# A change to a kernel

A Trainium2 kernel in Tile. Each change is traced through the code before it is run; then its result is given, and at the end why.

## The inputs

From the reference program:

~~~python
D_MODEL = 1024
BATCH = 1
SEQ = 1024
DEPTH = 1
CHUNK = 64
HEAD_DIM = 64
M_HEADS = 4
R_HEADS = 6
W_HEADS = 6
M_WIDTH = M_HEADS * HEAD_DIM
R_WIDTH = R_HEADS * HEAD_DIM
W_WIDTH = W_HEADS * HEAD_DIM
MIX_WIDTH = M_WIDTH + R_WIDTH + W_WIDTH
CONV_WIDTH = 4
W_LORA = 64
A_LORA = 64
G_LORA = 128
D_FF = -(-8 * D_MODEL // (3 * 256)) * 256
M_COLS = 4 * M_WIDTH + 2 * M_HEADS
R_COLS = 4 * R_WIDTH
W_COLS = 3 * W_WIDTH + W_LORA + A_LORA + G_LORA
P_COLS = M_COLS + R_COLS + W_COLS
RMS_EPS = 1e-6
HEAD_LN_EPS = 1e-5
RWKV_LN_EPS = 64e-5
ROPE_BASE = 10000.0
M_INIT = -1e30
kernel_name = "hybrid_mlstm_retention_rwkv7_trunk"
_first_inputs = setup_inputs
_narrow_inputs = setup_inputs
~~~

The reference program's inputs, by name, type and shape:

~~~text
x: float32 [1, 1024, 1024]
w_in: float32 [1, 1024, 3976]
ln1_g: float32 [1, 1024]
ln2_g: float32 [1, 1024]
lnf_g: float32 [1024]
m_conv: float32 [1, 4, 512]
m_b_i: float32 [1, 4]
m_b_f: float32 [1, 4]
m_ln_g: float32 [1, 256]
rw_mu: float32 [1, 1408]
rw_w0: float32 [1, 384]
rw_w_up: float32 [1, 64, 384]
rw_a0: float32 [1, 384]
rw_a_up: float32 [1, 64, 384]
rw_g_up: float32 [1, 128, 384]
rw_k_k: float32 [1, 384]
rw_k_a: float32 [1, 384]
rw_r_k: float32 [1, 384]
rw_ln_g: float32 [1, 384]
rw_ln_b: float32 [1, 384]
w_out: float32 [1, 1024, 1024]
w_gate: float32 [1, 1024, 2816]
w_up: float32 [1, 1024, 2816]
w_down: float32 [1, 2816, 1024]
~~~

## The kernel

This version passes the check below. Parts that the changes do not touch are left out, as marked.

~~~python
# ... lines 1 to 5 stand in the diff
import concourse.tile as tile
from concourse import mybir
from concourse._compat import with_exitstack
F32 = mybir.dt.float32
F32R = mybir.dt.float32r
AF = mybir.ActivationFunctionType
ALU = mybir.AluOpType
AX = mybir.AxisListType
PSUM = bass.MemoryType.PSUM
DRAM = bass.MemoryType.DRAM
P = 128
T = 1024
D = 1024
HF = 512
KT = 8
# ... lines 21 to 27 left out
VEC = {}
# ... lines 29 to 36 left out
CST = {}
_n = 0
for _name, _w in (
    ("ident", 128), ("bones", 128), ("ind", 2), ("mask_k", 64), ("mask_r", 64), ("reset", 128), ("causal", 128), ("center", 128),
# ... lines 41 to 46 left out
def trunk_kernel(ctx: ExitStack, tc: tile.TileContext, a: dict, out: bass.AP):
    nc = tc.nc
    V, S, G, PE, SY = nc.vector, nc.scalar, nc.gpsimd, nc.tensor, nc.sync
    const = ctx.enter_context(tc.tile_pool(name="const", bufs=1))
    act = ctx.enter_context(tc.tile_pool(name="act", bufs=4))
    dram = ctx.enter_context(tc.tile_pool(name="dram", bufs=1, space=DRAM))
    WRAW, WHL = 3, 4
# ... lines 54 to 64 left out
    vec = const.tile([P, NVEC], F32, name="vec")
    SY.dma_start(out=vec, in_=a["vec"])
    def vc(name, i=0):
        lo = VEC[name][0] + i
        return vec[:, lo:lo + 1]
    def cc(name):
        lo, hi = CST[name]
        return cst[:, lo:hi]
    def split_hi(hi, src, scale=1.0):
        S.activation(hi, src, AF.Copy, scale=scale)
    def split_lo(lo, src, hi, eng=None):
        (eng or V).tensor_tensor(lo, src, hi.bitcast(F32), ALU.subtract)
# ... lines 77 to 80 left out
        SY.dma_start(out=raw, in_=src)
        return raw
    def w_split(raw, eng=None):
        hi, lo = (w_tile(*raw.shape[1:], n, F32R, WHL) for n in ("whi", "wlo"))
        split_hi(hi, raw)
        split_lo(lo, raw, hi, eng)
        return [(hi[:, j, :], lo[:, j, :]) for j in range(hi.shape[1])]
# ... lines 88 to 90 left out
        return split_parts([w_part(src[:, k:k + 4]) for k in (0, 4)], eng)
    def three(ps, w, xh, xl, ks=range(KT)):
        for k in ks:
# ... lines 94 to 101 stand in the diff
        live = [[0.0, None, g] for g in gens + sharing]
        holder = None
        while live:
            ready = [math.inf if (holder and s is not holder and s[2] in sharing) else
# ... lines 106 to 112 stand in the diff
                live.remove(s)
            elif isinstance(got, str):
                s[0], s[1] = clock[0], got
            else:
                clock[0] += got[0]
                s[0], s[1] = clock[0] + got[1], None
# ... lines 119 to 125 stand in the diff
            for j, s in enumerate(acc):
                PE.matmul(ps[:, t:t + 1], lhsT=s[:, t * P:(t + 1) * P], rhs=ones1, start=(j == 0), stop=(j == len(acc) - 1))
        ms = pool.tile([P, KT], F32, name="ms", tag=f"ms{tag}")
        V.tensor_scalar(ms[:, :ntt], ps[:, :ntt], 1.0 / D, RMS_EPS, ALU.mult, ALU.add)
        G.tensor_tensor(dst[:, :ntt], ms[:, :ntt], neghalf[:, :ntt], ALU.pow)
    def rms_expand(ps, rstd, t0, n):
        for t in range(n):
            PE.matmul(ps[:, t * P:(t + 1) * P], lhsT=rstd[:, t0 + t:t0 + t + 1].broadcast_to([P, P]),
                      rhs=ident, start=True, stop=True)
    two = (0, 1)
    ym_dram = [dram.tile([HF, 256], F32, name=f"ym_dram{h}", tag=f"ym_dram{h}") for h in two]
    yw_dram = [dram.tile([2, P, HF], F32, name=f"yw_dram{h}", tag=f"yw_dram{h}") for h in two]
    gate_dram = [dram.tile([6, P, HF], F32, name=f"gate_dram{h}", tag=f"gate_dram{h}") for h in two]
    add_dram = [dram.tile([3, P, HF], F32, name=f"add_dram{h}", tag=f"add_dram{h}") for h in two]
    mqk_dram = [dram.tile([4, P, HF], F32, name=f"mqk_dram{h}", tag=f"mqk_dram{h}") for h in two]
    v_dram = [dram.tile([HF, 2048], F32, name=f"v_dram{h}", tag=f"v_dram{h}") for h in two]
    GT = const.tile([P, 2, KT, 4], F32, name="GT")
    rstd = const.tile([P, KT], F32, name="rstd_x")
    rdec = const.tile([P, KT, 6], F32, name="rdec")
    rhalf = const.tile([P, KT], F32, name="rhalf")
    RS = const.tile([P, T], F32, name="RS")
    def rows_of(q):
        return slice(q * 64, (q + 1) * 64)
    big = ctx.enter_context(tc.tile_pool(name="big", bufs=2))
    ph1 = ctx.enter_context(ExitStack())
# ... lines 151 to 158 stand in the diff
            return t[:, 0:HF]
        n = int(np.prod(shape[1:]))
        v = t[:shape[0], 0:n]
# ... lines 162 to 166 left out
    xh, xl = zip(*([act.tile([P, KT, HF], F32R, name="act", tag="act") for _ in two] for _ in two))
    raw = [big.tile([P, KT, HF], F32, name="x_raw", tag="E") for _ in two]
    cst = const.tile([P, NCST], F32, name="cst")
    def load_x(h, k, n=2):
        SY.dma_start(out=raw[h][:, k:k + n], in_=a["xT"][:, k:k + n, h * HF:(h + 1) * HF])
# ... lines 172 to 180 left out
    SY.dma_start(out=cst, in_=a["cst"])
    first += [w_cm(2), [sb.tile([P, KT, P], F32, name="first_w", tag="kb")]]
    SY.dma_start(out=first[2][0], in_=a["w_cm"][5])
    for k in (0, 2, 4, 6):
        load_x(1, k)
    ident = cc("ident")
    neghalf = const.tile([P, 16], F32, name="neghalf")
    G.memset(neghalf, -0.5)
    ones1 = const.tile([P, 1], F32, name="ones1")
    S.activation(ones1, neghalf[:, 0:1], AF.Copy, scale=-2.0)
    omu = const.tile([P, 11], F32, name="omu")
    V.tensor_scalar(omu, vec[:, VEC["mu"][0]:VEC["mu"][1]], -1.0, 1.0, ALU.mult, ALU.add)
    hka = const.tile([P, 3], F32, name="hka")
    V.tensor_scalar(hka, vec[:, VEC["k_a"][0]:VEC["k_a"][1]], 0.5, None, ALU.mult)
    oka = const.tile([P, 3], F32, name="oka")
    V.tensor_scalar(oka, vec[:, VEC["k_a"][0]:VEC["k_a"][1]], -0.5, 1.0, ALU.mult, ALU.add)
    hw0 = const.tile([P, 3], F32, name="hw0")
    V.tensor_scalar(hw0, vec[:, VEC["w0"][0]:VEC["w0"][1]], 0.5, None, ALU.mult)
    ha0 = const.tile([P, 3], F32, name="ha0")
    V.tensor_scalar(ha0, vec[:, VEC["a0"][0]:VEC["a0"][1]], 0.5, None, ALU.mult)
    up = sb.tile([P, 384], F32, name="up", tag="up")
    SY.dma_start(out=up, in_=a["wa_up"])
    sums = [[tmp(name="sqa") for _ in two] for _ in two]
    def split_x(h, k):
        xt, hi = raw[h][:, k, :], xh[h][:, k, :]
        S.activation(hi, xt, AF.Copy, scale=vc("ln1_g", k))
        V.scalar_tensor_tensor(xl[h][:, k, :], in0=xt, scalar=vc("ln1_g", k), in1=hi.bitcast(F32),
                               op0=ALU.mult, op1=ALU.subtract)
    def square_x(h, k):
        xt, acc = raw[h][:, k, :], sums[h][k % 2]
        sq = tmp(name="sq") if k > 1 else acc
        S.activation(sq, xt, AF.Square)
# ... lines 213 to 226 left out
    def scale_x():
        h = len(scaled)
        scaled.append(h)
        rms_stats(sb, sums[h], 4, "a", rstd[:, 4 * h:4 * h + 4])
        ps = misc_tile()
        rms_expand(ps, rstd, 4 * h, 4)
        S.copy(out=RS[:, h * HF:(h + 1) * HF], in_=ps)
        if h:
            G.tensor_scalar(rhalf, rstd, 0.5, None, ALU.mult)
            G.tensor_tensor(rdec, rstd.unsqueeze(2).broadcast_to([P, KT, 6]),
                            cc("kdec").unsqueeze(1).broadcast_to([P, KT, 6]), ALU.mult)
# ... lines 238 to 245 left out
    w_hi, w_lo = (sb.tile([P, KT, P], F32R, name="first_hl", tag="X", bufs=2) for _ in two)
# ... lines 247 to 249 left out
    def proj(*tiles, ws=None, between=iter(())):
        ws = ws or [load_w(a["w_cm"][idx], V) for idx, _ in tiles]
        for h in range(2):
            for (idx, done), w in zip(tiles, ws):
                ps = acc_tile()
                for ks in QUARTERS:
                    three(ps, w, xh[h], xl[h], ks)
                    next(between, None)
                    if ks.stop < KT:
                        yield PART, 0.0, True
                done(h, ps)
                yield (PART, 0.0, True) if h == 0 or w is not ws[-1] else (PART, 0.0)
# ... lines 262 to 265 left out
    carries = sb.tile([P, 11], F32, name="carry", tag="carry")
# ... lines 267 to 287 left out
    def rwkv_proj():
        rp = lambda: tmp((P, HF + 1), "rp")
        tiles = [shift_mix(0, rp, lambda: sb.tile([P, HF], F32, name="wa", tag="wa", bufs=2), take_wa)]
        for i in range(3):
# ... lines 292 to 299 left out
            if i == 0:
                yield from proj(*tiles[:3], ws=first, between=x_steps())
                tiles = tiles[3:]
            for tile_ in tiles:
# ... lines 304 to 309 stand in the diff
            for h in range(2):
                yield f"rkv{i}{h}"
                if i:
                    yield f"chain{i - 1}{h}"
                yield from rwkv_half(i, h, *(rkv[n, i, h] for n in "rkv"))
    def rwkv_half(i, h, r, k, v):
        ch = slice(i * P, (i + 1) * P)
        pa = misc_tile()
        PE.matmul(pa, lhsT=up[64:128, ch], rhs=wa[h][64:128, :], start=True, stop=True)
        pw = misc_tile()
        PE.matmul(pw, lhsT=up[0:64, ch], rhs=wa[h][0:64, :], start=True, stop=True)
        th = tmp(name="th")
        S.activation(th, pa, AF.Tanh, scale=0.5, bias=ha0[:, i:i + 1])
        kk = tmp(name="kk")
        S.activation(kk, k, AF.Copy, scale=vc("k_k", i))
        t1 = tmp(name="t1")
        S.activation(t1, kk, AF.Square)
        pn = misc_tile()
        for t in range(4):
            PE.matmul(pn[:, 2 * t:2 * t + 2], lhsT=t1[:, t * P:(t + 1) * P], rhs=cc("ind"), start=True, stop=True)
# ... lines 330 to 336 stand in the diff
        pb = misc_tile()
        PE.matmul(pb, lhsT=cc("bones"), rhs=t1, start=True, stop=True)
        V.tensor_tensor(t1, pb, v, ALU.mult)
        S.activation(t1, t1, AF.Identity, bias=vc("ln_b", i))
        SY.dma_start(out=add_dram[h][i], in_=t1)
        X = sb.tile([P, 8, 2, 64], F32, name="X", tag="X", bufs=2)
        pt = misc_tile()
        for t in range(4):
            PE.matmul(pt[:, t * P:(t + 1) * P], lhsT=v[:, t * P:(t + 1) * P], rhs=cc("center"), start=True, stop=True)
        p4 = pt.rearrange("p (t q d) -> p t q d", t=4, q=2)
        S.copy(out=X[64:128, 1::2, 0, :], in_=p4[64:128, :, 0, :])
        S.copy(out=X[0:64, 0::2, 1, :], in_=p4[0:64, :, 1, :])
        S.copy(out=X[64:128, 0::2, 0, :], in_=p4[0:64, :, 0, :])
        S.copy(out=X[0:64, 1::2, 1, :], in_=p4[64:128, :, 1, :])
        cs = tmp(name="cs")
        S.activation(cs, pw, AF.Tanh, scale=0.5, bias=hw0[:, i:i + 1])
        V.tensor_scalar(cs, cs, 0.5, 0.5, ALU.mult, ALU.add)
        for z in (slice(z, z + P) for z in range(0, HF, P)):
            V.tensor_tensor_scan(cs[:, z], data0=cc("reset"), data1=cs[:, z], initial=0.0, op0=ALU.mult, op1=ALU.add)
        er = tmp((P, 8, 65), "er")
        G.memset(er[:, :, 0:1], 1.0)
        S.activation(er[:, :, 1:65], c3(cs), AF.Exp, scale=-EDEC)
        ek = cs
# ... lines 360 to 366 stand in the diff
                PE.matmul(pe[rows_of(q), t * P:(t + 1) * P],
                          lhsT=rn[:, 2 * t + q:2 * t + q + 1].broadcast_to([P, 64]), rhs=ident,
                          start=True, stop=True)
# ... lines 370 to 423 stand in the diff
            for h in range(2):
                yield f"ab{i}{h}"
                E, ab_d = hv_E[i, h]
                MN = sb.tile([P, 32, 32], F32, name="MN", tag="MN")
                R = sb.tile([P, 8, 32], F32, name="R", tag="R")
# ... lines 429 to 435 stand in the diff
                V.tensor_tensor(MN[:, 1:30:2], MN[:, 1:30:2], tv, ALU.add)
                for u in range(1, 31, 2):
                    n, w = (u + 4) // 4, 31 - u
                    tv = sb.tile([P, 256], F32, name="rt", tag="tq", bufs=2)[:, 0:2 * n * w].rearrange("p (s j t) -> p s j t", j=2, t=w)
                    V.tensor_tensor(tv, R[:, 0:n, u:u + 2].unsqueeze(3).broadcast_to([P, n, 2, w]),
                                    MN[:, u:u + 2, u + 1:32].unsqueeze(1).broadcast_to([P, n, 2, w]), ALU.mult)
                    for j in range(2):
                        V.tensor_tensor(R[:, 0:n, u + 1:32], R[:, 0:n, u + 1:32], tv[:, :, j], ALU.add)
                yield 0.0, INV
                r_d = dram.tile([2, 2, 8, 32, 32], F32, name="r_d", tag=f"r_d{i}{h}")
                rf = R.rearrange("p s t -> p (s t)")
                for g in range(4):
                    G.memset(rf[lane(g), g::36], 1.0)
                SY.dma_start(out=r_d.rearrange("b q c (j g) t -> g (b q c) j t", g=4), in_=R)
# ... lines 450 to 475 stand in the diff
    def rwkv_chain_pair(i):
        st = None
        for h in range(2):
            yield f"inv{i}{h}"
            yield f"prep{i}{h}"
            E, X, dl = (hv[i, h][n] for n in ("E", "X", "dl"))
            for c in range(8):
                if c == 7 and h == 0:
                    yield f"prep{i}1"
                if c % 4 == 0:
                    if len(yws) > 1:
                        yield f"out{len(yws) - 2}"
                    yw = sb.tile([P, 4, 64], F32, name="yw", tag="yw", bufs=2)
                    var = sb.tile([P, 4], F32, name="yvar", tag="yvar", bufs=2)
                first, last = h == 0 and c == 0, h == 1 and c == 7
                if first:
                    st = sb.tile([P, 64], F32, name="st", tag="st", bufs=2)
                    G.memset(st, 0.0)
# ... lines 494 to 540 stand in the diff
        yield "gate"
        for i in range(3):
            for h in range(2):
                yield f"prep{i}{h}"
                for b in range(2):
                    n = 4 * i + 2 * h + b
                    sl = slice(b * 256, b * 256 + 256)
                    gate = lambda: sb.tile([P, 256], F32, name="gate", tag="gate", bufs=2)
# ... lines 549 to 554 left out
                    yield f"yw{n}"
                    if i == 2:
                        yield f"proj{h}"
                    yw = yws[n]
                    pt = misc_tile()[:, 0:256]
                    for c in range(4):
                        for q in range(2):
                            o = rows_of(1 - q)
                            PE.matmul(pt[rows_of(q), c * 64:(c + 1) * 64], lhsT=yw[o, c, :], rhs=ident[o, o], start=True, stop=True)
                    signal(f"out{n}", 0.5)
                    V.tensor_tensor(gl, gl, pt, ALU.mult)
                    V.tensor_tensor(gl, gl, add, ALU.add)
                    if i < 2:
                        SY.dma_start(out=yw_dram[h][i][:, sl], in_=gl)
                    else:
# ... lines 570 to 576 stand in the diff
        def take(h, s):
            S.activation(s, s, AF.Tanh, scale=0.5)
            V.tensor_scalar(s, s, 0.5, 0.5, ALU.mult, ALU.add)
# ... lines 580 to 586 left out
        yield from proj(shift_mix(1, lambda: etmp(HF + 1, "gp"), lambda: etmp(name="sgl"), take))
        signal("gate", 5.0)
        yield 5.0, 0.0
    def mlstm_proj(j):
        carry = sb.tile([P, 3], F32, name="carry3", tag="carry3", bufs=2)
# ... lines 592 to 610 left out
        yield from proj((11 + j, conv))
    def tok_proj(g, ts=range(KT)):
        n = 264 if g == 0 else 256
        vh = {0: (0, 4), 5: (0, 4), 6: (0, 2)}.get(g)
        gc = {1: slice(0, 256), 6: slice(128, 256), 7: slice(0, 256)}.get(g)
        nv = vh[1] if vh else 0
        w = []
        for part in [w_part(a[f"w_tm{g}"][:, k:k + 2]) for k in range(0, KT, 2)]:
            if nv:
                heads = part[:, :, 0:64 * nv].rearrange("p k (h d) -> p k h d", d=64)
                mean = sb.tile([P, 2, nv], F32, name="wmean", tag="wmean", bufs=2)
                V.tensor_reduce(mean, heads, AX.X, ALU.add)
                V.tensor_scalar(mean, mean, 1.0 / 64, None, ALU.mult)
                G.tensor_tensor(heads, heads, mean.unsqueeze(3).broadcast_to([P, 2, nv, 64]), ALU.subtract)
            w += w_split(part, V)
        for t in ts:
            ps = acc_tile()
            o = ps[:, 0:n]
            h, sl = chunk_of(t)
# ... lines 630 to 638 stand in the diff
                S.activation(GT[:, :, t, :], o[:, 256:264].rearrange("p (w h) -> p w h", h=4), AF.Copy, scale=rstd[:, t:t + 1])
            elif g in (2, 3, 4):
                v4, o4 = (z.rearrange("p (h x d) -> p h x d", x=2, d=32) for z in (vt, o))
                cs = rot[:, t, :].rearrange("p (w x d) -> p w x d", w=2, x=2)
                b4 = etmp(256, "vb").rearrange("p (h x d) -> p h x d", x=2, d=32)
                V.scalar_tensor_tensor(vt.rearrange("p (h d) -> p h d", d=64), in0=o.rearrange("p (h d) -> p h d", d=64),
                                       scalar=rstd[:, t:t + 1], in1=rot[:, t:t + 1, 0:64].broadcast_to([P, 4, 64]),
                                       op0=ALU.mult, op1=ALU.mult)
                for x in range(2):
                    V.scalar_tensor_tensor(b4[:, :, x, :], in0=o4[:, :, 1 - x, :], scalar=rstd[:, t:t + 1],
                                           in1=cs[:, 1, x:x + 1, :].broadcast_to([P, 4, 32]), op0=ALU.mult, op1=ALU.mult)
                G.tensor_tensor(v4, v4, b4, ALU.add)
            elif vh:
                h0 = 4 * (g - 5)
                V.tensor_tensor(vt[:, 0:64 * nv].rearrange("p (h d) -> p h d", d=64),
                                o[:, 0:64 * nv].rearrange("p (h d) -> p h d", d=64),
                                rdec[:, t, h0:h0 + nv].unsqueeze(2).broadcast_to([P, nv, 64]), ALU.mult)
            if gc:
                S.activation(vt[:, gc], o[:, gc], AF.Tanh, scale=rhalf[:, t:t + 1])
                G.tensor_scalar(vt[:, gc], vt[:, gc], 0.5, 0.5, ALU.mult, ALU.add)
                if g > 1:
# ... lines 660 to 666 stand in the diff
        return at.tile([P, 384], F32, name=name, tag="a", bufs=11)[0:parts, 0:n]
    rot = at.tile([P, KT, P], F32, name="rot", tag="rot")
    SY.dma_start(out=rot, in_=a["rot"])
    def mlstm_gates():
        lanes = [a_tile("gl", parts=32).rearrange("p (n t) -> p n t", n=3) for _ in two]
        ones, gi, gf, t0, t1, gg = (lanes[n // 3][:, n % 3] for n in range(6))
        G.memset(ones, 1.0)
        pt = misc_tile()
        for w in range(2):
            PE.transpose(out=pt[0:32, w * P:(w + 1) * P], in_=GT[:, w].rearrange("p c h -> p (c h)"), identity=ident)
        V.tensor_scalar(gi, pt[0:32, 0:P], vc("b_i")[0:32], None, ALU.add)
        V.tensor_scalar(gf, pt[0:32, P:2 * P], vc("b_f")[0:32], None, ALU.add)
        V.scalar_tensor_tensor(t0, in0=gf, scalar=-1.0, in1=gf, op0=ALU.mult, op1=ALU.min)
        S.activation(t0, t0, AF.Exp)
        S.activation(t0, t0, AF.Ln, bias=1.0)
        V.scalar_tensor_tensor(t0, in0=gf, scalar=0.0, in1=t0, op0=ALU.min, op1=ALU.subtract)
        V.tensor_tensor_scan(gf, data0=ones, data1=t0, initial=0.0, op0=ALU.mult, op1=ALU.add)
        V.tensor_tensor(gg, gi, gf, ALU.subtract)
        V.tensor_tensor_scan(t1, data0=ones, data1=gg, initial=M_INIT, op0=ALU.mult, op1=ALU.max)
        bl_d = dram.tile([2, 32], F32, name="bl_d", tag="bl_d")
        SY.dma_start(out=bl_d[0].unsqueeze(1), in_=t1[:, P - 1:P])
        SY.dma_start(out=bl_d[1].unsqueeze(1), in_=gf[:, P - 1:P])
        m2 = at.tile([4, 2, 8], F32, name="m2", tag="m2")
        for w in range(2):
            SY.dma_start(out=m2[:, w], in_=bl_d[w].rearrange("(c h) -> h c", h=4))
        mp = at.tile([4, 9], F32, name="mp4", tag="mp4")
# ... lines 693 to 695 left out
        SY.dma_start(out=mp_d.rearrange("(c h) -> h c", h=4), in_=mp[:, 0:8])
        mpl = at.tile([32, 1], F32, name="mpl", tag="mpl")
        SY.dma_start(out=mpl, in_=mp_d.unsqueeze(1))
        V.tensor_scalar(t1, t1, mpl, None, ALU.max)
        ng = at.tile([32, 1], F32, name="ngl", tag="ngl")
        V.tensor_scalar(ng, t1[:, P - 1:P], -1.0, None, ALU.mult)
        g_d = dram.tile([32, P], F32, name="g_d", tag="g_d")
        SY.dma_start(out=g_d, in_=t1)
        V.tensor_tensor(gf, gf, t1, ALU.add)
        S.activation(gf, gf, AF.Exp, scale=-1.0)
        S.activation(gi, t1, AF.Exp, scale=-1.0, bias=mpl)
        S.activation(t0, gg, AF.Exp, bias=ng)
        V.tensor_scalar(t0, t0, 0.125, None, ALU.mult)
        dec = at.tile([32, 1], F32, name="dec", tag="dec")
        S.activation(dec, mpl, AF.Exp, bias=ng)
        d_d = dram.tile([32], F32, name="d_d", tag="d_d")
        SY.dma_start(out=d_d.unsqueeze(1), in_=dec)
        decr = at.tile([P, 8, 2], F32, name="decr", tag="decr")
        dfull = at.tile([P, 32], F32, name="dfull", tag="dfull")
        SY.dma_start(out=dfull, in_=d_d.unsqueeze(0).broadcast_to([P, 32]))
        dv = dfull.rearrange("r (c p q) -> r q c p", q=2, p=2)
        for q in range(2):
            S.copy(out=decr[rows_of(q)], in_=dv[rows_of(q), q])
        tok = at.tile([P, 4, 8, 4], F32, name="gtok", tag="gtok")
        pt = misc_tile()
        for w, z in enumerate((gg, gf, gi, t0)):
            PE.transpose(out=pt[:, w * 32:(w + 1) * 32], in_=z, identity=ident[0:32, 0:32])
        S.copy(out=tok, in_=pt[:, 0:P].rearrange("p (w c h) -> p w c h", w=4, c=8))
        mg.update(g_d=g_d, decr=decr, gs=tok[:, 0], emr=tok[:, 1], iw=tok[:, 2], sw=tok[:, 3])
    CS, RR = {}, {}
    def head_norm(y, n, eps, sq, gate):
        S.activation(sq, y, AF.Square)
        var = sb.tile([P, 8], F32, name="var", tag="var", bufs=2)[:, 0:n]
        V.tensor_reduce(var, sq, AX.X, ALU.add)
        norm_factor(y, var, n, eps)
        G.tensor_tensor(y, y, gate, ALU.mult)
    def norm_factor(y, var, n, eps):
        V.tensor_scalar(var, var, 1.0 / 64, eps, ALU.mult, ALU.add)
        G.tensor_tensor(var, var, neghalf[:, 0:n], ALU.pow)
        G.tensor_tensor(y, y, var.unsqueeze(2).broadcast_to([P, n, 64]), ALU.mult)
    def chunk_of(c):
        return c // 4, slice((c % 4) * P, (c % 4) * P + P)
    def mlstm_load(c):
        h2, sl = chunk_of(c)
        qT, kT = (a_tile("mq", 256).rearrange("p (k t) -> p k t", k=2) for _ in two)
        for z, k0 in ((qT, 0), (kT, 2)):
            SY.dma_start(out=z, in_=mqk_dram[h2][k0:k0 + 2, :, sl].rearrange("k p t -> p k t"))
        MV = a_tile("MV", 260).rearrange("p (h d) -> p h d", h=4)
        G.memset(MV[:, :, 64:65], 1.0)
        SY.dma_start(out=MV[:, :, 0:64], in_=v_dram[h2][sl, 0:256].rearrange("p (h d) -> p h d", d=64))
# ... lines 746 to 755 left out
    def mlstm_chunk(c, qT, kT, MV, ws):
        h2, sl = chunk_of(c)
        og = a_tile("og", 256)
        SY.dma_start(out=og, in_=v_dram[h2][sl, 256:512])
        hh = a_tile("hh", 260).rearrange("p (h d) -> p h d", h=4)
        scores = [misc_tile() for _ in two]
        for p in range(2):
            for q, pss in enumerate(scores):
                rows = rows_of(q)
                PE.matmul(pss[:, p * P:(p + 1) * P], lhsT=kT[rows, p, :], rhs=qT[rows, p, :], start=True, stop=True)
        for q, pss in enumerate(scores):
            rows = rows_of(q)
# ... lines 768 to 803 left out
    def mlstm_finish(c, hh, og):
        h2, sl = chunk_of(c)
        y = hh[:, :, 0:64]
        dn = at.tile([P, 4], F32, name="dn", tag="dn", bufs=2)
        V.scalar_tensor_tensor(dn, in0=hh[:, :, 64], scalar=-1.0, in1=hh[:, :, 64], op0=ALU.mult, op1=ALU.max)
# ... lines 809 to 811 left out
        head_norm(y, 4, 1e-5, a_tile("ysq", 256).rearrange("p (h d) -> p h d", d=64), og.rearrange("p (h d) -> p h d", d=64))
        SY.dma_start(out=ym_dram[h2][sl].rearrange("p (h d) -> p h d", d=64), in_=y)
    def ret_load(c):
        h2, sl = chunk_of(c)
        tiles = []
# ... lines 817 to 821 left out
    def ret_chunk(c, qt, kt, RV):
        h2, sl = chunk_of(c)
# ... lines 824 to 834 left out
        for p in range(3):
            for q, pss in enumerate(scores):
                rows = rows_of(q)
                PE.matmul(pss[:, p * P:(p + 1) * P], lhsT=kT[rows, p, :], rhs=qT[rows, p, :], start=True, stop=True)
        for q, pss in enumerate(scores):
            rows = rows_of(q)
# ... lines 841 to 845 left out
            if c:
                for p in range(3):
                    PE.matmul(p3[:, p, :], lhsT=qT[rows, p, :], rhs=RR["t"][rows, p, :], start=(p == 0), stop=False,
                              skip_group_check=True)
            for p in range(3):
                hd = 2 * p + q
                PE.matmul(p3[:, p, :], lhsT=sw[:, p, :], rhs=RV[:, hd * 64:hd * 64 + 64], start=(c == 0), stop=True,
                          skip_group_check=True)
# ... lines 854 to 869 left out
    def ret_finish(c, y):
        h2, sl = chunk_of(c)
        rg = a_tile("rg").rearrange("p (h d) -> p h d", d=64)
        SY.dma_start(out=rg, in_=v_dram[h2][sl, 1664:2048].rearrange("p (h d) -> p h d", d=64))
        head_norm(y, 6, 1e-5, a_tile("ysq").rearrange("p (h d) -> p h d", d=64), rg)
    def ret_store(c, y):
        h2, sl = chunk_of(c)
        yh, yl = yT[h2]
        pt = misc_tile()
# ... lines 879 to 885 left out
    def norms():
        for h in range(2):
# ... lines 888 to 890 left out
            for t in range(0, 4, 2):
# ... lines 892 to 894 left out
                for k in range(2):
                    pt = misc_tile()[:, 0:256]
                    for j in range(2):
                        PE.transpose(out=pt[:, j * P:(j + 1) * P], in_=ym[:, j, k * P:(k + 1) * P], identity=ident)
                    sl = slice(t * P, (t + 2) * P)
                    S.activation(yh[:, k, sl], pt, AF.Copy, scale=vc("m_ln_g", k))
                    V.scalar_tensor_tensor(yl[:, k, sl], in0=pt, scalar=vc("m_ln_g", k), in1=yh[:, k, sl].bitcast(F32),
                                           op0=ALU.mult, op1=ALU.subtract)
                yield 0.4, MIX
            for i in range(2):
                yield f"out{4 * i + 2 * h + 1}"
                yw = tmp(name="ywt")
                SY.dma_start(out=yw, in_=yw_dram[h][i])
                split_hi(yh[:, 5 + i], yw)
                split_lo(yl[:, 5 + i], yw, yh[:, 5 + i])
            yield f"out{9 + 2 * h}"
            yield f"ret{h}"
            signal(f"normed{h}", 2.0)
    def out_tile(h, d, w, between=iter(())):
        x = x2[h]
        ps = acc_tile()
        for ks in QUARTERS:
            three(ps, w, *yT[h], ks)
            next(between, None)
            yield
        V.tensor_tensor(x[:, d, :], x[:, d, :], ps, ALU.add)
        SY.dma_start(out=x2_dram[h][d], in_=x[:, d, :])
        if d == 0:
            sqa2.append(etmp(name="sqa2"))
            S.activation(sqa2[h], x[:, d, :], AF.Square)
        else:
            sq = etmp(name="sq2")
            S.activation(sq, x[:, d, :], AF.Square)
            G.tensor_tensor(sqa2[h], sqa2[h], sq, ALU.add)
        S.activation(x[:, d, :], x[:, d, :], AF.Copy, scale=vc("ln2_g", d))
    def load_residual(h):
        x2.append(big.tile([P, KT, HF], F32, name=f"x2_{h}", tag="E"))
        for d in range(KT):
            SY.dma_start(out=x2[h][:, d, :], in_=a["xT"][:, d, h * HF:(h + 1) * HF])
    def out_proj():
        yield "normed0"
        load_residual(0)
        for d in range(KT):
            w = load_w(a["w_out"][d])
            for n, _ in enumerate(out_tile(0, d, w)):
                if n < 3:
                    yield PART, 0.0, True
            yield PART, 0.0
        yield "normed1"
    def second_norm(h, after=1):
        for _ in range(after):
            yield
        rs = const.tile([P, 4], F32, name=f"rs{h}", tag=f"rs{h}")
        rms_stats(const, [sqa2[h]], 4, f"b{h}", rs)
# ... lines 949 to 952 left out
        S.copy(out=RS[:, h * HF:(h + 1) * HF], in_=pr)
    def fillers():
        yield from rwkv_gate()
        yield from tok_proj(0)
        for j in range(4):
            yield from mlstm_proj(j)
        mlstm_gates()
        yield from tok_proj(1)
        signal("qkv_m", 5.0)
        for g in range(2, 5):
            yield from tok_proj(g)
        for h in range(2):
            for g in range(5, 8):
                yield from tok_proj(g, range(4 * h, 4 * h + 4))
                if g == 6:
                    signal(f"qkv_r{h}", 5.0)
# ... lines 969 to 976 stand in the diff
            yield start
            args, before = load(ts.start), None
            yield 0.0, 6.0
            for t in ts:
# ... lines 981 to 983 left out
                yield cost, ATT
# ... lines 985 to 989 left out
                yield 0.0, NORM
                before = y
                if t % 4 == 3:
                    if store:
                        yield 0.0, ATT
# ... lines 995 to 1001 left out
    with ExitStack() as ph3:
        sb = ph3.enter_context(tc.tile_pool(name="sb3", bufs=1, reuse_waits="tile"))
# ... lines 1004 to 1008 left out
        def split(n, ks, src):
            hi, lo = op[n]
            split_hi(hi[:, ks, :], src)
            split_lo(lo[:, ks, :], src, hi[:, ks, :])
# ... lines 1013 to 1031 left out
        hi0, lo0 = (act.tile([P, KT, HF], F32R, name="act", tag="act") for _ in two)
# ... lines 1033 to 1056 left out
        def product(ps, n, w, start, stop, between=iter(())):
            hi_x, lo_x = op[n]
            for k in range(4):
                hi, lo = w[k]
# ... lines 1061 to 1089 left out
        def wino(j, m):
# ... lines 1091 to 1118 left out
            st = state.setdefault(j, {})
# ... lines 1120 to 1127 left out
            def mult(n, w):
                if n == order[0]:
                    if m == 0:
                        st["work"] = big.tile([P, KT, HF], F32, name="work", tag="E")
# ... lines 1132 to 1179 left out
        def take(h, g, parts=None):
# ... lines 1181 to 1184 left out
            hi, lo = ah[h, "t", g]
# ... lines 1186 to 1216 left out
                    box["ps"] = chain_tile()
# ... lines 1218 to 1253 left out
        last = len(items)
# ... lines 1255 to 1279 left out
def _constants():
    f = np.float32
    c = np.zeros((P, NCST), f)
    def put(name, val):
        lo, hi = CST[name]
# ... lines 1285 to 1302 left out
    rot = np.concatenate([cos, cos, -sin, sin], axis=1).reshape(KT, P, P).transpose(1, 0, 2)
    return c, np.ascontiguousarray(rot, f)
def _layout(inp):
# ... lines 1306 to 1327 left out
    def put(name, val):
        lo, hi = VEC[name]
        vec[:, lo:hi] = val
    col = lambda v: v.reshape(-1, P).T
# ... lines 1332 to 1359 left out
~~~

## The check

Each version is built for the chip and then run in the instruction-level simulator with its race detector on. The run must end, and the outputs must be finite and agree with the reference within bounds. A version can fail by a data race, a semaphore race, a deadlock, NaN or inf, wrong values, a read of memory that it has not written, or a refusal by the build. The simulator fills memory that was never written with NaN and refuses most reads of bytes that still belong to an earlier tile. Tile gives a tile its slot at its first write; tiles of one tag take their slots in the order in which the code first writes them, while other ready work may be reordered; a deadlock over slots is found when the kernel is built.

## Change 1, to the kernel above

~~~diff
--- before.py
+++ after.py
@@ -1,5 +1,5 @@
 import math
-from contextlib import ExitStack
+from contextlib import ExitStack, nullcontext
 from itertools import chain
 import numpy as np
 import concourse.bass as bass
@@ -94,8 +94,9 @@
             hi, lo = w[k]
             PE.matmul(ps, lhsT=hi, rhs=xh[:, k, :], start=(k == 0), stop=False)
             PE.matmul(ps, lhsT=hi, rhs=xl[:, k, :], start=False, stop=False)
-            PE.matmul(ps, lhsT=lo, rhs=xh[:, k, :], start=False, stop=(k == KT - 1))
-    clock, events = [0.0], {}
+            dense[0] = PE.matmul(ps, lhsT=lo, rhs=xh[:, k, :], start=False, stop=(k == KT - 1)).ins
+    clock, events = [10.0], {}
+    dense = [None]
     def signal(name, after=0.0):
         events[name] = clock[0] + after
     def weave(gens, sharing):
@@ -106,7 +107,8 @@
                      max(s[0], events.get(s[1], math.inf)) if s[1] else s[0] for s in live]
             clock[0] = max(clock[0], min(ready))
             s = next(s for s, r in zip(live, ready) if r <= clock[0])
-            got = next(s[2], None)
+            with nullcontext() if s[2] in sharing or dense[0] is None else tc.issue_after(dense[0]):
+                got = next(s[2], None)
             if s is holder:
                 holder = None
             if got is None:
@@ -119,7 +121,7 @@
                 if len(got) == 3:
                     holder = s
     QUARTERS = (range(0, 2), range(2, 4), range(4, 6), range(6, 8))
-    PART = 6 * 0.214
+    PART, TOK = 6 * 0.23, 12 * 0.47e-3
     def rms_stats(pool, acc, ntt, tag, dst):
         ps = misc_tile()
         for t in range(ntt):
@@ -151,8 +153,7 @@
     sb = ph1.enter_context(tc.tile_pool(name="sb", bufs=1, reuse_waits="tile"))
     at = ph1.enter_context(tc.tile_pool(name="at", bufs=1, reuse_waits="tile"))
     NT = 9
-    LAT = 0.93
-    CHAIN, INV, ATT, NORM, MIX = 3.51, 20.16, 3.09, 3.26, 1.28
+    LAT, CHAIN, INV, ATT, NORM, MIX = (1.4, 1.9), 4.2, 30.0, 4.0, 4.0, 1.6
     def tmp(shape=None, name="t"):
         t = sb.tile([P, 520], F32, name=name, tag="t", bufs=NT)
         if shape is None:
@@ -304,6 +305,8 @@
                 yield from proj(tile_)
             tiles = []
     c3 = lambda z: z.rearrange("p (c t) -> p c t", t=64)
+    kap = lambda q: slice(256 + 128 * q, 320 + 128 * q)
+    rcp = lambda q: slice(320 + 128 * q, 384 + 128 * q)
     hv, hv_E = {}, {}
     def rwkv_prep():
         for i in range(3):
@@ -330,7 +333,7 @@
         rn = sb.tile([P, 8], F32, name="rn", tag="rn")
         V.tensor_scalar(rn, pn[:, 0:8], 1e-24, None, ALU.max)
         G.tensor_tensor(rn, rn, neghalf[:, 0:8], ALU.pow)
-        yield 0.9, 3.0
+        yield 2.6, 4.0
         S.activation(t1, th, AF.Identity, scale=hka[:, i:i + 1], bias=oka[:, i:i + 1])
         V.tensor_tensor(k, k, t1, ALU.mult)
         V.scalar_tensor_tensor(t1, in0=r, scalar=vc("r_k", i), in1=k, op0=ALU.mult, op1=ALU.mult)
@@ -360,7 +363,7 @@
         S.activation(ek, cs, AF.Exp, scale=EDEC)
         if h:
             signal(f"taken{i}", 3.0)
-        yield 2.6, 5.0
+        yield 2.0, 6.0
         pe = misc_tile()
         for t in range(4):
             for q in range(2):
@@ -370,54 +373,57 @@
         V.tensor_tensor(kk, kk, pe, ALU.mult)
         V.tensor_scalar(th, th, -0.5, -0.5, ALU.mult, ALU.add)
         V.tensor_tensor(th, th, kk, ALU.mult)
-        E = big.tile([P, 8, 2, 256], F32, name="E", tag="E")
+        E = big.tile([P, 8, 512], F32, name="E", tag="E")
         kb = sb.tile([P, 8, 2, 64], F32, name="kb", tag="kb")
         for q in range(2):
             rows = rows_of(q)
             V.tensor_tensor(kb[rows, :, q, :], c3(th)[rows], c3(ek)[rows], ALU.mult)
             V.tensor_tensor(kb[rows, :, 1 - q, :], c3(k)[rows], c3(ek)[rows], ALU.mult)
-            V.tensor_tensor(E[rows, :, q, 128:192], c3(kk)[rows], er[rows, :, 0:64], ALU.mult)
-            G.tensor_tensor(E[rows, :, q, 192:256], c3(r)[rows], er[rows, :, 1:65], ALU.mult)
-        yield 0.9, 5.5
+            V.tensor_tensor(E[rows, :, kap(q)], c3(kk)[rows], er[rows, :, 0:64], ALU.mult)
+            G.tensor_tensor(E[rows, :, rcp(q)], c3(r)[rows], er[rows, :, 1:65], ALU.mult)
+        yield 1.2, 7.0
         for c0 in range(0, 8, 4):
             grams = [misc_tile().rearrange("p (c x) -> p c x", c=4) for _ in two]
+            prev = None
             for c in range(4):
                 for q, g4 in enumerate(grams):
                     rows = rows_of(q)
-                    PE.matmul(g4[:, c, :], lhsT=kb[rows, c0 + c, :, :].rearrange("p a t -> p (a t)"),
-                              rhs=E[rows, c0 + c, q, 128:256], start=True, stop=True)
+                    with tc.issue_after(prev.ins) if prev else nullcontext():
+                        prev = PE.matmul(g4[:, c, :], lhsT=kb[rows, c0 + c, :, :].rearrange("p a t -> p (a t)"),
+                                         rhs=E[rows, c0 + c, 256 + 128 * q:384 + 128 * q], start=True, stop=True)
             for q, g4 in enumerate(grams):
                 rows, orow = rows_of(q), rows_of(1 - q)
                 cs4 = slice(c0, c0 + 4)
                 msk = cc("mask_k").unsqueeze(1).broadcast_to([P, 4, 64])
-                V.tensor_tensor(E[orow, cs4, q, 192:256], g4[rows, :, 0:64], msk[rows], ALU.mult)
-                V.tensor_tensor(E[orow, cs4, q, 128:192], g4[orow, :, 0:64], msk[orow], ALU.mult)
-                V.tensor_tensor(E[:, cs4, q, 64:128], g4[:, :, 64:128],
+                V.tensor_tensor(E[orow, cs4, rcp(q)], g4[rows, :, 0:64], msk[rows], ALU.mult)
+                V.tensor_tensor(E[orow, cs4, kap(q)], g4[orow, :, 0:64], msk[orow], ALU.mult)
+                V.tensor_tensor(E[:, cs4, 64 + 64 * q:128 + 64 * q], g4[:, :, 64:128],
                                 cc("mask_r").unsqueeze(1).broadcast_to([P, 4, 64]), ALU.mult)
         dl = sb.tile([P, 8], F32, name="dl", tag="dl", bufs=3)
         G.tensor_copy(dl, er[:, :, 64])
         inv = rwkv_inverse_issue(i, h, E)
         hv_E[i, h] = E, inv
         signal(f"ab{i}{h}", 3.0)
-        yield 3.4, 3.0
+        yield 2.2, 4.0
         V.tensor_tensor(kb, kb, er[:, :, 64:65].unsqueeze(3).broadcast_to([P, 8, 2, 64]), ALU.mult)
         for c0 in range(0, 8, 4):
             pt = misc_tile()
             for c in range(4):
                 PE.transpose(out=pt[:, c * P:(c + 1) * P], in_=kb[:, c0 + c, :, :].rearrange("p a t -> p (a t)"),
                              identity=ident)
-            S.copy(out=E[:, c0:c0 + 4, :, 0:64], in_=pt.rearrange("p (c q d) -> p c q d", c=4, q=2))
+            S.copy(out=E[:, c0:c0 + 4, 0:384].rearrange("p c (q x) -> p c q x", q=2)[:, :, :, 0:64],
+                   in_=pt.rearrange("p (c q d) -> p c q d", c=4, q=2))
         hv[i, h] = dict(E=E, X=X, dl=dl)
         signal(f"prep{i}{h}", 1.0)
-        yield 0.9, 1.0
+        yield 1.0, 1.0
     blk = lambda q, b: slice((1 - q) * 64 + b * 32, (1 - q) * 64 + b * 32 + 32)
-    col = lambda b: slice(192 + b * 32, 224 + b * 32)
+    col = lambda q, b: slice(320 + 128 * q + b * 32, 352 + 128 * q + b * 32)
     lane = lambda g: slice(32 * g, 32 * g + 32)
     def rwkv_inverse_issue(i, h, E):
         ab_d = dram.tile([2, 2, 8, 32, 32], F32, name="ab_d", tag=f"ab_d{i}{h}")
         for q in range(2):
             for b in range(2):
-                SY.dma_start(out=ab_d[b, q].rearrange("c s t -> s c t"), in_=E[blk(q, b), :, q, col(b)])
+                SY.dma_start(out=ab_d[b, q].rearrange("c s t -> s c t"), in_=E[blk(q, b), :, col(q, b)])
         return ab_d
     def rwkv_inverse():
         for i in range(3):
@@ -429,7 +435,7 @@
                 SY.dma_start(out=MN, in_=ab_d.rearrange("b q c s t -> (b q c) (s t)").unsqueeze(0).broadcast_to([4, 32, 1024]))
                 for g in range(4):
                     S.copy(out=R[lane(g)], in_=MN[lane(g), g::4, :])
-                yield 0.0, 8.0
+                yield 0.0, 11.0
                 mf = MN.rearrange("p s t -> p (s t)")
                 tv = ev.tile([P, 516], F32, name="rt", tag="ev")[:, 0:480].rearrange("p (s t) -> p s t", t=32)
                 V.tensor_tensor(tv, mf[:, 34:34 + 15 * 66:66].unsqueeze(2).broadcast_to([P, 15, 32]), MN[:, 2:31:2], ALU.mult)
@@ -450,26 +456,26 @@
                 T11, Q = (sb.tile([P, 8, 32], F32, name="tq", tag="tq", bufs=2) for _ in two)
                 for q in range(2):
                     for b in range(2):
-                        SY.dma_start(out=E[blk(q, b), :, q, col(b)], in_=r_d[b, q].rearrange("c s t -> s c t"))
-                yield 0.0, 7.5
+                        SY.dma_start(out=E[blk(q, b), :, col(q, b)], in_=r_d[b, q].rearrange("c s t -> s c t"))
+                yield 0.0, 9.0
                 for q in range(2):
-                    V.transpose(out=T11[blk(q, 0)], in_=E[blk(q, 0), :, q, col(0)])
+                    V.transpose(out=T11[blk(q, 0)], in_=E[blk(q, 0), :, col(q, 0)])
                 pqr = misc_tile()
                 q3, r3 = (pqr[:, z:z + 256].rearrange("p (c t) -> p c t", c=8) for z in (0, 256))
                 for c in range(8):
                     for q in range(2):
-                        PE.matmul(q3[blk(q, 1), c, :], lhsT=E[blk(q, 0), c, q, col(1)], rhs=T11[blk(q, 0), c, :],
+                        PE.matmul(q3[blk(q, 1), c, :], lhsT=E[blk(q, 0), c, col(q, 1)], rhs=T11[blk(q, 0), c, :],
                                   start=True, stop=True)
                 for q in range(2):
                     S.copy(out=Q[blk(q, 1)], in_=q3[blk(q, 1)])
                 for c in range(8):
                     for q in range(2):
-                        PE.matmul(r3[blk(q, 0), c, :], lhsT=Q[blk(q, 1), c, :], rhs=E[blk(q, 1), c, q, col(1)],
+                        PE.matmul(r3[blk(q, 0), c, :], lhsT=Q[blk(q, 1), c, :], rhs=E[blk(q, 1), c, col(q, 1)],
                                   start=True, stop=True)
                 for q in range(2):
-                    S.copy(out=E[blk(q, 0), :, q, col(1)], in_=r3[blk(q, 0)])
+                    S.copy(out=E[blk(q, 0), :, col(q, 1)], in_=r3[blk(q, 0)])
                 signal(f"inv{i}{h}", 2.5)
-                yield 0.9, 3.0
+                yield 1.7, 3.0
     def rwkv_chain():
         for i in range(3):
             yield from rwkv_chain_pair(i)
@@ -494,47 +500,51 @@
                     for q in range(2):
                         G.memset(X[rows_of(q), 0, q, :], 0.0)
                 chn = chain_tile()
+                both = lambda q: slice(128 + 64 * q, 192 + 64 * q)
                 pm = sb.tile([P, 64], F32, name="pm", tag="pm", bufs=2)
                 for q in range(2):
-                    PE.matmul(chn[rows_of(1 - q), 0:64], lhsT=E[:, c, q, 128:192], rhs=X[:, c, q, :],
+                    PE.matmul(chn[rows_of(1 - q), 0:64], lhsT=E[:, c, kap(q)], rhs=X[:, c, q, :],
                               start=True, stop=True, skip_group_check=True)
                 S.copy(out=pm, in_=chn[:, 0:64])
-                yield 0.2, LAT
+                yield 0.4, LAT[0]
                 for q in range(2):
-                    PE.matmul(chn[rows_of(q), 64:128], lhsT=E[rows_of(1 - q), c, q, 192:256], rhs=pm[rows_of(1 - q), :],
+                    PE.matmul(chn[rows_of(q), 64:128], lhsT=E[rows_of(1 - q), c, rcp(q)], rhs=pm[rows_of(1 - q), :],
                               start=False, stop=True, skip_group_check=True)
                 for q in range(2):
                     d, o = rows_of(q), rows_of(1 - q)
-                    PE.matmul(chn[o, 192:256], lhsT=E[d, c, q, 192:256], rhs=st[d, :], start=False, stop=False,
+                    PE.matmul(chn[o, both(q)], lhsT=E[d, c, rcp(q)], rhs=st[d, :], start=False, stop=False,
                               skip_group_check=True)
                 S.copy(out=X[0:64, c, 0, :], in_=chn[0:64, 64:128])
                 S.copy(out=X[64:128, c, 1, :], in_=chn[64:128, 64:128])
-                yield 0.2, LAT
+                yield 0.5, LAT[1]
                 for q in range(2):
-                    if not last:
-                        PE.matmul(chn[rows_of(q), 128:192], lhsT=E[:, c, q, 0:64], rhs=X[:, c, q, :], start=False, stop=True,
-                                  skip_group_check=True)
-                for q in range(2):
-                    PE.matmul(chn[rows_of(1 - q), 192:256], lhsT=E[:, c, q, 64:128], rhs=X[:, c, q, :], start=False, stop=True,
-                              skip_group_check=True)
+                    o = rows_of(1 - q)
+                    if last:
+                        PE.matmul(chn[o, both(q)], lhsT=E[:, c, 64 + 64 * q:128 + 64 * q], rhs=X[:, c, q, :], start=False,
+                                  stop=True, skip_group_check=True)
+                    else:
+                        PE.matmul(chn[:, both(q)], lhsT=E[:, c, 128 * q:128 * q + 128], rhs=X[:, c, q, :], start=False,
+                                  stop=True, skip_group_check=True)
                 if not last:
                     nX, n = (X, c + 1) if c < 7 else (hv[i, 1]["X"], 0)
                     nst = sb.tile([P, 64], F32, name="st", tag="st", bufs=2)
                     for q in range(2):
                         d = rows_of(q)
-                        V.scalar_tensor_tensor(nX[d, n, q, :], in0=st[d, :], scalar=dl[d, c:c + 1],
-                                               in1=chn[d, 128:192], op0=ALU.mult, op1=ALU.add)
+                        V.scalar_tensor_tensor(nX[d, n, q, :], in0=st[d, :], scalar=dl[d, c:c + 1], in1=chn[d, both(q)],
+                                               op0=ALU.mult, op1=ALU.add)
                         G.tensor_copy(nst[d, :], nX[d, n, q, :])
-                S.copy(out=yw[:, c % 4, :], in_=chn[:, 192:256])
-                S.activation(sb.tile([P, 64], F32, name="ysq", tag="ysq"), chn[:, 192:256], AF.Square,
-                             accum_out=var[:, c % 4:c % 4 + 1])
+                for q in range(2):
+                    o = rows_of(1 - q)
+                    S.copy(out=yw[o, c % 4, :], in_=chn[o, both(q)])
+                    S.activation(sb.tile([P, 64], F32, name="ysq", tag="ysq")[o, :], chn[o, both(q)], AF.Square,
+                                 accum_out=var[o, c % 4:c % 4 + 1])
                 if not last:
                     st = nst
                 if c % 4 == 3:
                     norm_factor(yw, var, 4, 64e-5)
                     signal(f"yw{len(yws)}", 8.0)
                     yws.append(yw)
-                yield 0.4, CHAIN
+                yield 0.35, CHAIN
             signal(f"chain{i}{h}", 1.0)
     yws = []
     def rwkv_out():
@@ -570,7 +580,7 @@
                         yh, yl = yT[h]
                         split_hi(yh[:, 7, sl], gl)
                         split_lo(yl[:, 7, sl], gl, yh[:, 7, sl])
-                    yield 0.9, 0.0
+                    yield 0.7, 0.0
     def rwkv_gate():
         gup = a_tile("gup")
         SY.dma_start(out=gup, in_=a["g_up"])
@@ -630,9 +640,9 @@
             for k in range(KT):
                 PE.matmul(o, lhsT=xh[h][:, k, sl], rhs=w[k][0], start=(k == 0), stop=False)
                 PE.matmul(o, lhsT=xh[h][:, k, sl], rhs=w[k][1], start=False, stop=False)
-                PE.matmul(o, lhsT=xl[h][:, k, sl], rhs=w[k][0], start=False, stop=(k == KT - 1))
+                dense[0] = PE.matmul(o, lhsT=xl[h][:, k, sl], rhs=w[k][0], start=False, stop=(k == KT - 1)).ins
                 if k == 3:
-                    yield 12 * 0.42e-3 * n, 0.0, True
+                    yield TOK * n, 0.0, True
             vt = etmp(256, "vt")
             if g == 0:
                 S.activation(vt, o[:, 0:256], AF.Copy, scale=rstd[:, t:t + 1])
@@ -660,7 +670,7 @@
                     V.scalar_tensor_tensor(vt[:, gc], in0=o[:, gc], scalar=rstd[:, t:t + 1], in1=vt[:, gc],
                                            op0=ALU.mult, op1=ALU.mult)
             SY.dma_start(out=v_dram[h][sl, 256 * g:256 * g + 256], in_=vt)
-            cost = 12 * 0.42e-3 * n
+            cost = TOK * n
             yield (cost, 0.0, True) if t < ts.stop - 1 else (cost, 0.0)
     mg = {}
     def a_tile(name, n=384, parts=P):
@@ -969,8 +979,8 @@
             yT.append([act.tile([P, KT, HF], F32R, name="act", tag="act") for _ in two])
             signal(f"proj{h}", 5.0)
     def attention():
-        mlstm = ("mlstm", 2.6, mlstm_load, mlstm_chunk, mlstm_finish, None)
-        ret = ("ret", 4.0, ret_load, ret_chunk, ret_finish, ret_store)
+        mlstm = ("mlstm", 4.2, mlstm_load, mlstm_chunk, mlstm_finish, None)
+        ret = ("ret", 5.0, ret_load, ret_chunk, ret_finish, ret_store)
         for (name, cost, load, chunk, finish, store), start, ts in (
             (mlstm, "qkv_m", range(KT)), (ret, "qkv_r0", range(4)), (ret, "qkv_r1", range(4, KT)),
         ):
~~~

### Trace

Step 1. The hunks in order.
- Imports: `nullcontext` added.
- `three`: the third matmul is stored as `dense[0] = ... .ins`. The clock starts at 10.0 and `dense = [None]` is new.
- `weave`: steps of generators outside `sharing` run under `tc.issue_after(dense[0])`.
- Constants: `PART`, `TOK`, `LAT` (now a tuple), `CHAIN`, `INV`, `ATT`, `NORM`, `MIX`, and many yield costs.
- `kap`, `rcp`: new column slices. E changes from `[P, 8, 2, 256]` to `[P, 8, 512]` (tag "E"), with all its accesses.
- Grams: each matmul is issued after `prev`.
- Inverse: `col(q, b)` replaces `col(b)`.
- Chain: chn columns 128:256 regrouped by `both(q)`, one 128-row matmul per q, evacuations split by half.
- `tok_proj`: stores `dense[0]`, costs use `TOK`. Attention costs change.

Step 2. Names. `kap` and `rcp` are bound in the trunk body before any generator runs. `dense` is bound after `def three` but before any call, and the closure resolves late. `TOK` stands beside `PART`. The printed uses of `LAT` are `LAT[0]` and `LAT[1]`; any use in left-out lines is unseen. All printed uses of `col` in the trunk take two arguments; the one in `_layout` is a separate local. Whether a matmul returns an object with `.ins` rests on the builder, and nothing printed contradicts it.

Step 3. E map, per chunk of 512 columns.
- `kap(0)` = 256:320, `rcp(0)` = 320:384, `kap(1)` = 384:448, `rcp(1)` = 448:512.
- The mask_r product goes to `64 + 64 * q`: q=0 gives 64:128, q=1 gives 128:192.
- The transposed kb goes to `E[:, c0:c0 + 4, 0:384]` split as (q x) with x=192, first 64: q=0 gives 0:64, q=1 gives 192:256.

These eight blocks of 64 tile 0:512 without overlap. The size is 8×512 = 4096 elements, as before, so the slot is unchanged.

Step 4. Are all halves of kap and rcp written? For q=0, rows 0:64 of kap and rcp come from `c3(kk)[rows]` and `c3(r)[rows]`. Rows 64:128 come from `E[orow, cs4, rcp(q)]` and `E[orow, cs4, kap(q)]` out of g4. For q=1 the halves swap. The gram rhs `256 + 128 * q:384 + 128 * q` is kap then rcp, so g4 columns 0:64 are kap and 64:128 are rcp, which is how they are consumed. The mask_k products overwrite orow while the grams read rows, and `cs4` keeps each evacuation in its own four chunks, so the c0=0 evacuation does not touch operands of the c0=4 grams. Fully written.

Step 5. Inverse. `col(q, b)`: q=0 gives 320:352 and 352:384, q=1 gives 448:480 and 480:512, exactly `rcp(q)`. `blk(q, b)` lies in half 1-q, where the masked gram was put. The DMA out, the DMA back, the transpose and the matmuls all use the same pair. The 32-row transposes still see 8 blocks of 32 columns. No index differs.

Step 6. Does the merged matmul place state and output in the right rows? For q=0, lhsT columns 0:128 hold state then y. Rows 0:64 of chn receive state and rows 64:128 receive y. `d = rows_of(0)` = 0:64 is read by `in1=chn[d, both(q)]`; o = 64:128 is copied to yw. For q=1, columns 128:256 hold y then state. Rows 0:64 receive y and equal o; rows 64:128 receive state and equal d. The last chunk uses 64:128 and 128:192, the y blocks, into o. All agree.

Step 7. Written bits in chn, since one matmul must now accumulate in one half and overwrite in the other. At chunk start, q=0 with start=True writes rows 64:128, columns 0:64; q=1 does rows 0:64. By the Trainium skill's PSUM page each clears its quadrants over the whole bank. The 64:128 matmuls then set only those columns. The st matmuls with start=False write `chn[o, both(q)]`: rows 64:128 × 128:192 for q=0, rows 0:64 × 192:256 for q=1. Those bits were clear, so they overwrite and set.

The 128-row matmul into 128:192 then finds rows 64:128 set and adds, and rows 0:64 clear and overwrites with state. For 192:256 the halves swap. Halves are whole quadrants, so the per-quadrant bit sharing described there does no damage. In the last chunk only o is written and only o is read.

Step 8. Can the st matmul slip before the clearing one? Its operand st[d] is a G copy of nX[d, n, q], and the start=True matmul of the same q writes the same rows 1-q from that nX. The clearing matmul is traced earlier. Its X operand comes from the V write that G then copies, so that operand is ready sooner; what holds the order is Tile's bank tracking, which keeps the traced order of two matmuls into one bank of one tile. The merged matmul itself needs X from 64:128, which needs pm, which needs both clearing matmuls; it also overlaps the st output, so that order is a tracked dependence.

Step 9. Row tiles in chn: rows 0:64 are written by the row tile at 64 and rows 64:128 by the row tile at 0, then by the full array. Concurrent row tiles therefore land in different quadrants. The S and V reads of that bank are ordered by Tile's bank tracking, so no collision is opened.

Step 10. Split evacuation. `accum_out=var[o, c % 4:...]` covers 64:128 then 0:64, so var is whole before `norm_factor`. yw likewise. ysq is now two tiles of tag "ysq" per chunk, each half written and never read; one slot turns over on S. The V operation has one PSUM input, with st, dl and nX on the same rows d. Legal.

Step 11. Could `issue_after` close a cycle? `dense[0]` is always a matmul already traced, and `prev` likewise, so each edge points back in program order. No block spans a yield: `next` returns inside the outer one, and the gram block holds one matmul. The outer and gram blocks do nest; both edges point back. A cycle needs a slot whose release comes later in the trace than the wait on it.

Step 12. Slots under the new timing. The new constants change the interleaving. E, X and dl of pair i are held behind `yield f"chain{i - 1}{h}"`, yw behind `yield f"out{len(yws) - 2}"`, and chain reads behind `inv` and `prep`. Those are events, not times. The shared tags "t" (9) and "a" (11) and the misc PSUM tiles depend on the weave order, and the edges remove some freedom to reorder. Their full occupancy cannot be formed from the printed lines. In `rwkv_half`, `pw` stays live across one yield, as it already did, and no added tile is held across a yield.

Step 13. Weighing. No index, bit or operand fault was found. The riskiest new access is the 128-row matmul into `chn[:, both(q)]`, closed by the st matmul's `chn[o, both(q)]` with start=False after the two start=True clears. The remaining doubt is a slot deadlock from the retimed weave together with the added edges. The forecast is a pass.

Verdict before the run: it passes the check (chance of passing: 77 in 100).

### Result

The version passed the check.

## Why change 1 passed

A near version failed with a data race:

~~~text
PsumBankConflict: PSUM bank conflict (core 0): PE WRITE(chain_1470) and the earlier PE WRITE(chain_1470) both use PSUM bank 6, partitions 0-31, and nothing orders them: the earlier instruction is PE instruction #685 and engine PE is only synchronized with PE instructions through #672. PSUM collision: two Tensor Engine matmuls from different row tiles (stationary operands at SBUF partitions 64 and 0, tiling mode 64x64) write the same PSUM bank quadrant (partitions 0-63 and 0-63) without ordering. The PE array runs different row tiles of one tiling mode concurrently; on trn2 this is NRT error 1004 (PSUM_COLLISION) at 4 or more fp32 columns per matmul and silently wrong sums at 1-2 columns.
[cut]
~~~

From that version to this one (the hunks that bear on the fault; 4 others are left out):

~~~diff
--- before.py
+++ after.py
@@ -188,7 +188,4 @@
     neghalf = const.tile([P, 16], F32, name="neghalf")
     G.memset(neghalf, -0.5)
-    ident2 = const.tile([P, 64], F32, name="ident2")
-    for q in two:
-        G.tensor_copy(ident2[rows_of(q)], ident[rows_of(q), rows_of(q)])
     ones1 = const.tile([P, 1], F32, name="ones1")
     S.activation(ones1, neghalf[:, 0:1], AF.Copy, scale=-2.0)
@@ -510,7 +507,4 @@
                               start=True, stop=True, skip_group_check=True)
                 S.copy(out=pm, in_=chn[:, 0:64])
-                if not last:
-                    dg = sb.tile([P, 64], F32, name="dg", tag="dg", bufs=2)
-                    G.tensor_scalar(dg, ident2, dl[:, c:c + 1], None, ALU.mult)
                 yield 0.4, LAT[0]
                 for q in range(2):
@@ -521,7 +515,4 @@
                     PE.matmul(chn[o, both(q)], lhsT=E[d, c, rcp(q)], rhs=st[d, :], start=False, stop=False,
                               skip_group_check=True)
-                    if not last:
-                        PE.matmul(chn[d, both(q)], lhsT=dg[d, :], rhs=st[d, :], start=False, stop=False,
-                                  skip_group_check=True)
                 S.copy(out=X[0:64, c, 0, :], in_=chn[0:64, 64:128])
                 S.copy(out=X[64:128, c, 1, :], in_=chn[64:128, 64:128])
@@ -540,9 +531,10 @@
                     for q in range(2):
                         d = rows_of(q)
-                        S.copy(out=nX[d, n, q, :], in_=chn[d, both(q)])
+                        V.scalar_tensor_tensor(nX[d, n, q, :], in0=st[d, :], scalar=dl[d, c:c + 1], in1=chn[d, both(q)],
+                                               op0=ALU.mult, op1=ALU.add)
                         G.tensor_copy(nst[d, :], nX[d, n, q, :])
                 for q in range(2):
                     o = rows_of(1 - q)
-                    V.tensor_copy(yw[o, c % 4, :], chn[o, both(q)])
+                    S.copy(out=yw[o, c % 4, :], in_=chn[o, both(q)])
                     S.activation(sb.tile([P, 64], F32, name="ysq", tag="ysq")[o, :], chn[o, both(q)], AF.Square,
                                  accum_out=var[o, c % 4:c % 4 + 1])
~~~

The easiest place to break is `chn`, one PSUM bank that both row tiles write. The PSUM page and the message give the deciding rule: TensorE writes from different row tiles of one tiling mode must not meet unordered in one bank quadrant.

In the passing chain the half-height writes keep one row tile per output half. `chn[rows_of(q), 64:128]` takes `E[rows_of(1 - q), ...]`, and `chn[o, both(q)]` takes `E[d, ...]` with `o` opposite `d`. Partitions 0-63 are therefore fed only from SBUF partition 64, and 64-127 only from 0. The other writes contract over all 128 rows.

The near version added `chn[d, both(q)]` with `lhsT=dg[d, :]`. For q=0 that writes partitions 0-63 from row tile 0, beside writes to the same partitions from row tile 64, matching the message's "64 and 0" and "0-63 and 0-63". The partner is likely the q=0 `pm` matmul or the q=1 `st` matmul; the message does not name it. Here the decayed state is added by `V.scalar_tensor_tensor(nX[d, n, q, :], ...)`, so that write is gone.

The PSUM page also quotes AWS barring different row tiles from one bank altogether, while its measured collisions share a quadrant. Different quadrants for two row tiles on a chip: not run.

The trace in hindsight. The forecast was right. Step 9 decided it: it paired each half of `chn` with its row tile, which is exactly what the near version breaks.

Step 8 is false for the first chunk: "Its operand st[d] is a G copy of nX[d, n, q]". There `st` comes from `G.memset(st, 0.0)` and the state rows of `X` from `G.memset(X[rows_of(q), 0, q, :], 0.0)`. Its "ready sooner" argument does not cover that trip.

The nesting in step 11 assumed that the preparation generator is outside `sharing`, whose call is left out. Step 12 left slot occupancy open; the pass settles that this build finds no slot deadlock.

To carry over. When a small matmul is added to or moved within a shared PSUM bank, list for each output quadrant the start partition and tiling mode of every stationary operand that writes it, and require one row tile or a real order between those of one tiling mode.
